# A change to a kernel

A Trainium2 kernel in raw Bass. Each change is traced through the code before it is run; then its result is given, and at the end why.

## The inputs

From the reference program:

~~~python
D_MODEL = 1024
BATCH = 1
SEQ = 512
DEPTH = 1
GDN_HEADS = 4
GDN_DK = 64
GDN_DV = 64
GDN_CONV = 4
GDN_CHUNK = 64
MOBA_HEADS = 4
MOBA_HD = 64
MOBA_BLOCK = 256
MOBA_TOPK = 3
MOBA_QCHUNK = 32
MLA_HEADS = 4
MLA_Q_LORA = 192
MLA_KV_LORA = 128
MLA_NOPE = 64
MLA_ROPE = 32
MLA_V = 64
MLA_QBLOCK = 128
ROPE_THETA = 10000.0
S5_GROUP = 16
S5_GROUPS = 16
S5_WIDTH = S5_GROUP * S5_GROUPS
S5_STATE = 64
D_FF = 2816
FFN_CONV = 3
EPS = 1e-6
GDN_W = GDN_HEADS * GDN_DV
MOBA_W = MOBA_HEADS * MOBA_HD
MLA_W = MLA_HEADS * MLA_V
D_MIX = GDN_W + MOBA_W + MLA_W + S5_WIDTH
SPLITS = (GDN_HEADS * GDN_DK, GDN_HEADS * GDN_DK, GDN_W, GDN_W, GDN_HEADS, GDN_HEADS,
          MOBA_W, MOBA_W, MOBA_W,
          MLA_Q_LORA, MLA_KV_LORA, MLA_ROPE,
          S5_WIDTH)
N_IN = sum(SPLITS)
kernel_name = 'hymba_style_hybrid_trunk'
~~~

The reference program's inputs, by name, type and shape:

~~~text
x: float32 [1, 512, 1024]
norm1_g: float32 [1, 1024]
w_in: float32 [1, 1024, 2408]
gdn_conv_w: float32 [1, 4, 768]
gdn_a_log: float32 [1, 4]
gdn_dt_bias: float32 [1, 4]
gdn_norm_g: float32 [1, 64]
mla_q_norm_g: float32 [1, 192]
mla_w_uq: float32 [1, 192, 384]
mla_kv_norm_g: float32 [1, 128]
mla_w_ukv: float32 [1, 128, 512]
s5_lam_re: float32 [1, 16, 64]
s5_lam_im: float32 [1, 16, 64]
s5_b_re: float32 [1, 16, 64, 16]
s5_b_im: float32 [1, 16, 64, 16]
s5_c_re: float32 [1, 16, 16, 64]
s5_c_im: float32 [1, 16, 16, 64]
s5_d: float32 [1, 16, 16]
s5_log_dt: float32 [1, 16]
s5_glu_w: float32 [1, 256, 256]
s5_glu_b: float32 [1, 256]
w_out: float32 [1, 1024, 1024]
norm2_g: float32 [1, 1024]
ffn_w_up: float32 [1, 1024, 5632]
ffn_conv_w: float32 [1, 3, 5632]
ffn_w_down: float32 [1, 2816, 1024]
final_norm_g: float32 [1024]
~~~

## The kernel

This version passes the check below. Parts that the changes do not touch are left out, as marked.

~~~python
import math
from contextlib import ExitStack
import numpy as np
import concourse.bass as bass
from concourse import mybir
F32 = mybir.dt.float32
F32R = mybir.dt.float32r
BF16 = mybir.dt.bfloat16
ALU = mybir.AluOpType
ACT = mybir.ActivationFunctionType
AX = mybir.AxisListType
P = 128
L = 512
TT = L // P
D = 1024
KD = D // P
H = 4
HD = 64
PAIRS = H // 2
CH = 64
NCH = L // CH
QLORA, KVLORA, ROPE, MLA_QK = 192, 128, 32, 96
G, GW, NS = 16, 16, 64
ST = G * NS // P
HALF = L // 2
DFF = 2816
JF = DFF // P
EPS = 1e-6
BIG = 1e30
ROUND = 1.5 * 2.0 ** 23
TWO_PI = (6.28125, 1.9350051879882812e-3, 3.0199159819567529e-7)
A_Q, A_K, A_V, A_Z, A_A, A_B, M_Q, M_K, M_V, C_Q, C_KV, C_KR, S_U = (
    0, 256, 512, 768, 1024, 1028, 1032, 1288, 1544, 1800, 1992, 2120, 2152)
PROJ = [
# ... lines 35 to 43 left out
LEVELS = 6
UNITS = 2 * H * TT
PN = {name: n for n, (name, _) in enumerate(PROJ)}
NPROJ = len(PROJ)
N_OUT0 = NPROJ
N_UP0 = N_OUT0 + KD
N_DOWN0 = N_UP0 + 2 * JF
RING = 4
RAW = 2
V_N1, V_N2, V_CONV, V_QN, V_KVN, V_GLUB, V_SD, V_GN, V_LRE, V_LIM, V_LDT, V_DTB, V_ALOG, V_ROWS = (
    0, 8, 16, 40, 42, 43, 45, 47, 48, 56, 64, 72, 73, 74)
_CONSTS = [("ident", 128), ("istack", 64), ("blockones", 128), ("ones", 128), ("dmask", 64),
# ... lines 56 to 61 left out
CONST_COLS = _at
def constants():
    c = np.zeros((P, CONST_COLS), np.float32)
    def put(name, a):
        c[:a.shape[0], CO[name]:CO[name] + a.shape[1]] = a
# ... lines 67 to 88 left out
    put("ropec", np.tile(np.concatenate([cos, cos]), (4, 1)))
    put("ropes", np.tile(np.concatenate([-sin, sin]), (4, 1)))
# ... lines 91 to 95 left out
def hybrid_trunk(nc, a):
    ctx = ExitStack()
    with ctx:
        def sb(name, shape, dt=F32):
            return ctx.enter_context(nc.sbuf_tensor(name, shape, dt))
        def sem(name):
            return ctx.enter_context(nc.semaphore(name))
# ... lines 103 to 118 left out
        FREE = nc.sbuf_bytes_remaining // 4 - 64
# ... lines 120 to 122 left out
        def take(name, n, at=None):
            start = top[0] if at is None else at
            if at is None:
                top[0] += n
            assert start + n <= FREE, (name, start + n, FREE)
            spans[name] = (start, n)
            return arena[:, start:start + n]
# ... lines 130 to 136 left out
        BD = {n: take("bd" + n, 2 * L).rearrange("p (c a i) -> p c a i", c=NCH, a=2) for n in bd_names}
        cp_names = ["DT", "X", "M1", "VP"]
        CP = {n: take("cp" + n, L).rearrange("p (c i) -> p c i", c=NCH) for n in cp_names}
# ... lines 140 to 147 left out
        work = [take(f"work{n}", L).rearrange("p (h t) -> p h t", h=2) for n in range(8)]
# ... lines 149 to 170 left out
        def works(n, m):
            at = spans[f"work{n}"][0]
            return arena[:, at:at + m * L]
# ... lines 174 to 185 left out
        ps = ctx.enter_context(nc.psum_tensor("ps", [P, 8 * L], F32))
        def bank(b, n=L):
            return ps[:, b * L:b * L + n]
# ... lines 189 to 201 left out
        w_used = sem("w_used")
# ... lines 203 to 274 left out
        unrot_prod = sem("s5_unrotated_products")
        xs_ready = sem("s5_states_ready")
# ... lines 277 to 304 left out
        up_tap = sem("up_first_tap")
        up_conv = sem("up_conv_done")
        up_silu = sem("up_silu_done")
        g_ready = sem("g_ready")
        g_h = sem("g_high_ready")
        g_l = sem("g_low_ready")
        down_done = sem("down_done")
# ... lines 312 to 314 left out
        def C(name, w=None, lo=0, hi=P, off=0):
            w = w or dict(_CONSTS)[name]
            return const[lo:hi, CO[name] + off:CO[name] + off + w]
# ... lines 318 to 325 left out
        def wk(t, slot, w=P):
            return t[:, slot, :].rearrange("p (k n) -> p k n", k=KD)[:, :, 0:w]
        def flat4(t):
            return t.rearrange("p c i -> p (c i)")[0:4, :]
# ... lines 330 to 334 left out
        z_ready = sem("z_silu_ready")
        gout_done = sem("gdn_output_ready")
        vp_ready = sem("beta_v_ready")
        s5mix_h = sem("s5_mix_high")
        attmix_h = sem("attention_mix_high")
        gmix_h = sem("gdn_mix_high")
        s5mix_l = sem("s5_mix_low")
        attmix_l = sem("attention_mix_low")
        gmix_l = sem("gdn_mix_low")
        y_ready_inv = sem("inverse_transposed_ready")
        out_done = sem("out_product_token_tile_done")
        down_done = sem("down_product_token_tile_done")
        mv_t = sem("moba_v_transposed")
        mv_ready = sem("moba_v_ready")
        HT_BANKS = [4, 5, 2, 3, 4, 5, 2, 3]
        YT = ps[0:64, 2 * L:4 * L].rearrange("p (c n) -> p c n", c=NCH)
        rA, rB, rC, rD = flat4(CP["X"]), flat4(CP["M1"]), moq[1][0:4, :], moq[0][0:4, :]
        def slot(n):
            return n % RING
        def arrived(n):
            extra = 16 * (len(PROJ[PN["misc"]][1]) - 1) if n % RAW == PN["misc"] % RAW and n >= PN["misc"] else 0
            return w_loaded[n % RAW], 16 * (n // RAW + 1) + extra
        EXTRA = [16 * (len(PROJ[PN["misc"]][1]) - 1) if r == PN["misc"] % RAW else 0 for r in range(RAW)]
        CONV_TILES = [PN[f"{t}{p}"] for p in range(PAIRS) for t in "qkv"]
        VALUE_TILES = [PN[f"mv{p}"] for p in range(PAIRS)]
# ... lines 360 to 365 left out
        copied = dict(freed_by)
        for p, n in enumerate(VALUE_TILES):
            freed_by[n] = (mv_ready, p + 1)
        mvT = gv[0]
        def blocks(t, c):
            return t[:, c].rearrange("p a i -> p (a i)")
        def flat(t):
            return t.rearrange("p c i -> p (c i)")
        def inverse_steps(p):
            levels = [(step, (p, l)) for l in range(1, LEVELS) for step in ("m1", "m2")]
            return [("m1", (p, 0))] + levels + [("yt", p), ("guw", p)]
        def recurrence(p):
            return [("grec", (p, c)) for c in range(NCH)] + [("gout", p), ("gouT", p)]
        def woven(chain, fill):
            out, done = [], 0
            for m, step in enumerate(chain):
                part = fill[len(fill) * m // len(chain):len(fill) * (m + 1) // len(chain)]
                if part:
                    out += part[0][0]
                out.append(step)
                for n, (before, after) in enumerate(part):
                    out += (before if n else []) + after
            return out
        def proj(*names):
            return [("proj", PN[n]) for n in names]
        ORDER = proj("q0", "k0") + [("table", 0)] + proj("v0") + [("silu", 0), ("gsq", 0)] + proj("misc")
# ... lines 392 to 408 left out
        MLA_BANKS = [5, 6, 7, 0, 1, 5, 6, 7]
        def head_of(u):
            return u // 16, (u // 4) % 4, u % 4
        SCALE = (HD ** -0.5, MLA_QK ** -0.5)
        MIX_BANK = 0
        def transposed_bank(u):
            return (7, 1)[u % 2]
# ... lines 416 to 418 left out
        VROW_DMAS = 14
# ... lines 420 to 422 left out
        def _(sp):
# ... lines 424 to 426 left out
            def load(n, r, dst, src):
                if n is not None and not (isinstance(n, int) and n < RAW):
                    sp.wait_ge(w_l, n - RAW + 1)
                sp.dma_start(dst, src).then_inc(w_loaded[r], 16)
            def load_proj(n):
                r = n % RAW
                for m, (at, col, width) in enumerate(PROJ[n][1]):
                    load(n if m == 0 else None, r, wk(w_raw, r)[:, :, at:at + width],
                         w_in_v[:, :, col:col + width])
            def load_out(k):
                load(N_OUT0 + k, (N_OUT0 + k) % RAW, w_raw[:, (N_OUT0 + k) % RAW, :], w_out_v[k])
            def load_up(i, b, e):
                load(N_UP0 + 4 * i + 2 * b + e, e, wk(w_raw, e),
                     w_up_v[:, :, bass.ds((2 * i + b) * P + e * DFF, P)])
            def load_down(k, r):
                load(N_DOWN0 + k, r, w_raw[:, r, :], w_dn_v[k])
# ... lines 443 to 448 left out
            for k in range(4):
                load_out(k)
            sp.wait_ge(xs_ready, 2 * ST)
            uq_v = a["mla_w_uq"][0].rearrange("r (h n) -> r h n", h=H)
            for k, r0, r1 in ((0, 0, P), (1, P, QLORA)):
# ... lines 454 to 466 left out
            for b in range(2):
                for e in range(2):
                    load_up(0, b, e)
            sp.wait_ge(w_used, N_UP0)
            sp.dma_start(fing, a["final_norm_g"].rearrange("(a n) -> a n", a=1).broadcast_to([P, D])).then_inc(s_fing, 16)
            with sp.Fori(1, JF // 2) as i:
# ... lines 473 to 484 left out
        def rotated_sum(pool, s):
            pool.wait_ge(rot_prod, s + 1)
            if s:
                pool.wait_ge(y_ps, s)
            pool.tensor_tensor(work[4], work[0], work[1], ALU.add).then_inc(rot_sum, 1)
            pool.tensor_tensor(work[5], work[2], work[3], ALU.subtract).then_inc(rot_sum, 1)
        @block.gpsimd
        def _(pool):
# ... lines 493 to 505 left out
            def low(n, r, s):
                pool.wait_ge(w_h, n + 1)
                pool.tensor_tensor(w_lo[:, s, :], w_raw[:, r, :], w_hi[:, s, :].bitcast(F32),
                                   ALU.subtract).then_inc(w_l, 1)
            def low_at(n):
                low(n, n % RAW, slot(n))
            pool.wait_ge(cleared, 4)
            pool.wait_ge(s_ldt, 16)
            pool.tensor_scalar(vrows[V_LDT:V_LDT + 8, :].rearrange("s (g n) -> s g n", g=2),
                               ldt[V_LDT:V_LDT + 8, :].unsqueeze(2).broadcast_to([ST, 2, NS]), 1.0, 0.0,
                               ALU.mult, ALU.add).then_inc(ldt_rows, 1)
            pool.wait_ge(ldt_rows, 1)
            for n in range(3):
                low_at(n)
            nxt = 3
            def v_blocks(p):
                pool.wait_ge(silu_done, 3 * (p + 1))
                if p:
                    pool.wait_ge(uw_ps, p)
                vv = gv[p].rearrange("p (c i) -> p c i", c=NCH)
                pool.wait_ge(bd_cleared, 1)
                for e in range(2):
                    pool.tensor_scalar(BD["Y"][64 * e:64 * e + 64, :, e, :], vv[64 * e:64 * e + 64], 1.0, 0.0,
                                       ALU.mult, ALU.add).then_inc(vbd_ready, 1)
                    pool.wait_ge(vbd_ready, 2 * p + e + 1)
            for step, arg in ORDER:
# ... lines 532 to 535 left out
                elif step == "gsq":
                    p = arg
                    if p:
                        pool.wait_ge(gkk_used, 4 * p)
                        pool.wait_ge(o_ps, NCH * p)
                    for m, (f, t) in enumerate((("DT", gq[p]), ("VP", gk[p]))):
                        pool.wait_ge(silu_done, 3 * p + m + 1)
                        pool.tensor_tensor(flat(CP[f]), t, t, ALU.mult).then_inc(gsq, 1)
                elif step == "gkk":
                    v_blocks(arg)
                elif step == "bu":
                    rotated_sum(pool, arg)
                elif step == "scan":
                    s = arg
                    pool.wait_ge(unrot_prod, s + 1)
                    pool.tensor_tensor(work[4], work[0], work[1], ALU.subtract).then_inc(xs_ready, 1)
                    pool.tensor_tensor(work[5], work[2], work[3], ALU.add).then_inc(xs_ready, 1)
            for n in range(nxt, N_UP0):
                low_at(n)
            with pool.Fori(0, JF // 2) as i:
                for b in range(2):
                    for e in range(2):
                        low(N_UP0 + 4 * i + 2 * b + e, e, 2 * b + e)
            with pool.Fori(0, 5) as i:
                for b in range(4):
                    low(N_DOWN0 + 4 * i + b, b % 2, b)
            for k in range(20, JF):
                low(N_DOWN0 + k, k % 2, k % 4)
        @block.scalar
        def _(act):
            chain = [0]
            def link(ins):
                chain[0] += 1
                ins.then_inc(act_step, 1)
                act.wait_ge(act_step, chain[0])
            act.wait_ge(vclear, 1)
            def row(r0, rows_n, src, c0=0, w=P):
                act.dma_start(vrows[r0:r0 + rows_n, c0:c0 + w], src).then_inc(s_vrows, 16)
# ... lines 574 to 587 left out
            row(V_ALOG, 1, a["gdn_a_log"], w=H)
            def use_ln_exp():
                act.preload_act_table_set("natural_log_exp_and_others")
            use_ln_exp()
# ... lines 592 to 596 left out
            link(act.activation(small[:, 4:8], small[:, 0:4], ACT.Ln, scale=1.0 / D, bias=fixed[:, 0:1]))
            act.activation(small[:, 4:8], small[:, 4:8], ACT.Exp, scale=-0.5).then_inc(xsq, 1)
            def high(n, r, s, where=None):
                sem_, val = where or arrived(n)
                act.wait_ge(sem_, val)
                if not (isinstance(n, int) and n < RING):
                    act.wait_ge(w_used, n - RING + 1)
                act.activation(w_hi[:, s, :], w_raw[:, r, :], ACT.Copy).then_inc(w_h, 1)
            def high_at(n):
                high(n, n % RAW, slot(n))
# ... lines 607 to 617 left out
            S = lambda k: s5p[:, k, :]
            act.activation(S(2), vec[:, V_LDT:V_LDT + 8], ACT.Exp).then_inc(s5_act, 1)
            act.wait_ge(s5_dve, 1)
            act.activation(S(9), S(3), ACT.Exp).then_inc(s5_act, 1)
            act.wait_ge(s5_dve, 2)
            act.activation(S(7), S(6), ACT.Sin).then_inc(s5_act, 1)
            act.activation(S(8), S(16), ACT.Sin).then_inc(s5_act, 1)
            def mix_high(pr):
                act.wait_ge(pv_done, 8 * (pr + 1))
                act.activation(hT_hi[:, 2 + pr, :], bank(MIX_BANK), ACT.Copy).then_inc(attmix_h, 1)
            nxt = 3
            COPY_TO = {"u0": su[0], "u1": su[1], "z0": gz[0], "z1": gz[1], "cq0": cq[0], "cq1": cq[1], "ckv": ckv,
                       "mq0": moq[0], "mq1": moq[1], "mk0": mok[0], "mk1": mok[1], "misc": misc}
            n_conv = 0
            for step, arg in ORDER:
# ... lines 633 to 665 left out
                elif step == "gnorm":
# ... lines 667 to 672 left out
                    act.activation(flat(CP["DT"]), flat(CP["DT"]), ACT.Exp, scale=-0.5,
                                   bias=fixed[:, 1:2]).then_inc(grn, 1)
                    act.activation(flat(CP["VP"]), flat(CP["VP"]), ACT.Exp, scale=-0.5).then_inc(grn, 1)
                elif step == "zsilu":
                    for z in range(PAIRS):
# ... lines 678 to 685 left out
                elif step == "rows" and arg == 0:
# ... lines 687 to 691 left out
                    use_ln_exp()
                    act.activation(small[0:4, 0:1], vec[0:4, V_ALOG:V_ALOG + 1], ACT.Exp).then_inc(row_act, 1)
                    link(act.activation(rB, rB, ACT.Exp, scale=-1.0))
                    act.activation(rB, rB, ACT.Ln, bias=fixed[0:4, 2:3]).then_inc(row_act, 1)
                elif step == "rows":
                    act.wait_ge(row_dve, 2)
                    act.activation(rB, rows[0:4, :], ACT.Exp).then_inc(row_act, 1)
                    act.activation(rows[96:100, :], rD, ACT.Exp).then_inc(row_act, 1)
                elif step == "gates":
                    p = arg
                    act.wait_ge(gbc, 2 * p + 1)
                    act.activation(flat(CP["M1"]), bank(2), ACT.Exp).then_inc(egam, 1)
                    act.activation(glast, bank(2).rearrange("p (c i) -> p c i", c=NCH)[:, :, CH - 1], ACT.Exp).then_inc(egam, 1)
                    act.wait_ge(gnormed, 2 * p + 2)
                    kk = gk[p].rearrange("p (c i) -> p c i", c=NCH)
# ... lines 707 to 711 left out
                    act.wait_ge(dt_arg, p + 1)
                    act.activation(flat(CP["DT"]), flat(CP["DT"]), ACT.Exp).then_inc(dt_ready, 1)
                elif step in ("m1", "yt"):
                    if step == "yt" or arg[1]:
                        act.wait_ge(yt_ps, LEVELS * (arg if step == "yt" else arg[0]) + (LEVELS if step == "yt" else arg[1]))
                        for e in range(2):
                            act.activation(BD["Y"][64 * e:64 * e + 64, :, e, :], YT[:, :, CH * e:CH * e + CH],
                                           ACT.Copy).then_inc(y_ready_inv, 1)
                elif step == "guw":
                    p = arg
                    act.wait_ge(uw_ps, p + 1)
                    act.activation(flat(CP["VP"]), bank(4), ACT.Copy).then_inc(u_ready, 1)
                    act.activation(BD["KN"].rearrange("p c a i -> p (c a i)"), ps[:, 2 * L:4 * L], ACT.Copy).then_inc(wt_ready, 1)
                elif step == "gout":
                    p = arg
                    act.wait_ge(o_ps, NCH * (p + 1))
                    act.activation(flat(CP["M1"]), bank(2), ACT.Square).then_inc(o_sq, 1)
                    act.wait_ge(o_sum, p + 1)
                    link(act.activation(onorm[:, 1], onorm[:, 0], ACT.Ln, scale=1.0 / HD, bias=fixed[:, 0:1]))
                    act.activation(onorm[:, 1], onorm[:, 1], ACT.Exp, scale=-0.5).then_inc(o_fac, 1)
                elif step == "glu" and arg == 0:
                    act.preload_act_table(ACT.Gelu_apprx_tanh)
                    for f in range(2):
                        act.wait_ge(yd_ready, f + 1)
                        act.activation(su[f], su[f], ACT.Gelu_apprx_tanh).then_inc(gelu_ready, 1)
                elif step == "glu":
                    act.preload_act_table(ACT.Sigmoid)
                    for f in range(2):
                        act.wait_ge(glu_ps, f + 1)
                        act.activation(work[f].rearrange("p h t -> p (h t)"), bank(5 + f), ACT.Sigmoid,
                                       bias=vec[:, V_GLUB + f:V_GLUB + f + 1]).then_inc(glu_sig, 1)
                    act.wait_ge(w_used, NPROJ)
                    for f in range(2):
                        act.wait_ge(mix_tmp, f + 1)
                        act.activation(hT_hi[:, 6 + f, :], su[f], ACT.Copy).then_inc(s5mix_h, 1)
                elif step == "gmix":
                    p = arg
                    act.wait_ge(gout_done, p + 1)
                    act.wait_ge(w_used, NPROJ)
                    act.activation(hT_hi[:, p, :], gz[p], ACT.Copy).then_inc(gmix_h, 1)
                elif step == "mla" and arg == 0:
# ... lines 753 to 766 left out
                    link(act.activation(mrs[1], bank(6), ACT.Ln, scale=1.0 / KVLORA, bias=fixed[:, 0:1]))
                    act.activation(mrs[0], mrs[0], ACT.Exp, scale=-0.5).then_inc(mla_rn, 1)
                    act.activation(mrs[1], mrs[1], ACT.Exp, scale=-0.5).then_inc(mla_rn, 1)
                elif step == "mla" and arg == 1:
                    for pair in range(2):
# ... lines 772 to 779 left out
                        act.activation(k96[0:64, 2 * pair, :], bank(b)[0:64], ACT.Copy).then_inc(mla_ev, 1)
                        act.activation(k96[0:64, 2 * pair + 1, :], bank(b)[64:128], ACT.Copy).then_inc(mla_ev, 1)
                    act.wait_ge(krot, 1)
                    for h in range(1, H):
                        act.activation(k96[64:96, h, :], k96[64:96, 0, :], ACT.Copy).then_inc(kcopy, 1)
                    for m in range(2):
                        act.wait_ge(mla_ps, 7 + m)
                        act.activation(mlav[:, 2 * m:2 * m + 2, :].rearrange("p t n -> p (t n)"), bank(MLA_BANKS[6 + m]),
                                       ACT.Copy).then_inc(mla_ev, 1)
                elif step == "att_s":
                    u = arg
                    if u < 0:
                        act.preload_act_table(ACT.Exp)
                        act.wait_ge(w_l, N_OUT0 + RAW + 2)
                    if u + 1 < UNITS:
                        m, h, t = head_of(u + 1)
                        act.wait_ge(sc_max, u + 2)
                        if u >= 1:
                            act.wait_ge(pT_ps, u)
                        act.activation(prob[(u + 1) % 2][:, 0:P * (t + 1)], bank(5 + (u + 1) % 2, P * (t + 1)), ACT.Exp,
                                       bias=smx[:, 1, u + 1:u + 2], scale=SCALE[m],
                                       accum_out=smx[:, 2, u + 1:u + 2]).then_inc(p_exp, 1)
                elif step == "att_t":
                    u = arg
                    if 0 <= u < UNITS:
# ... lines 805 to 814 left out
            def up_split(i, b):
                for e in range(2):
                    n = N_UP0 + 4 * i + 2 * b + e
                    high(n, e, 2 * b + e, (w_loaded[e], 16 * (N_UP0 // 2 + 2 * i + b + 1) + EXTRA[e]))
            up_split(0, 0)
            use_ln_exp()
            def token_norm(t, ready, squared, col):
                act.wait_ge(ready, t + 1)
                act.activation(junk, x_sb[:, t, :], ACT.Square, accum_out=stat[:, col + t:col + t + 1]).then_inc(squared, 1)
                act.wait_ge(squared, 2 * t + 1)
                link(act.activation(stat[:, col + 4 + t:col + 5 + t], stat[:, col + t:col + t + 1], ACT.Ln,
                                    scale=1.0 / D, bias=fixed[:, 0:1]))
                act.activation(stat[:, col + 4 + t:col + 5 + t], stat[:, col + 4 + t:col + 5 + t], ACT.Exp,
                               scale=-0.5).then_inc(squared, 1)
            act.wait_ge(w_used, N_UP0 - 1)
            for t in range(TT):
                token_norm(t, x2_ready, x2_sq, 0)
# ... lines 832 to 834 left out
            def up_evac(i, b):
                j = 2 * i + b
                act.wait_ge(w_used, N_UP0 + 2 * j + 2)
                if not (isinstance(j, int) and j < 2):
                    act.wait_ge(g_ready, j - 1)
                for e in range(2):
                    act.activation(conv[2 * b + e], bank(2 * b + e), ACT.Copy,
                                   scale=taps[:, 2, e * JF + j, :]).then_inc(up_tap, 1)
                act.wait_ge(up_conv, 2 * j + 1)
                act.activation(conv[2 * b], conv[2 * b], ACT.Silu).then_inc(up_silu, 1)
            act.preload_act_table(ACT.Silu)
# ... lines 846 to 848 left out
            up_evac(0, 1)
            up_split(1, 1)
            up_evac(1, 0)
            with act.Fori(2, JF // 2) as i:
                up_split(i, 0)
                up_evac(i - 1, 1)
                up_split(i, 1)
                up_evac(i, 0)
            def g_high(k, s):
                act.activation(hT_hi[:, s, :], g_sb[:, k, :], ACT.Copy).then_inc(g_h, 1)
            for k in range(2):
                high(N_DOWN0 + k, k, k, (w_loaded[k], 16 * (N_DOWN0 // 2 + 1) + EXTRA[k]))
            up_evac(JF // 2 - 1, 1)
            act.wait_ge(w_used, N_DOWN0)
            for k in range(4):
                if k == 0:
                    act.wait_ge(g_ready, JF)
                g_high(k, k)
                if k >= 2:
                    high(N_DOWN0 + k, k % 2, k, (w_loaded[k % 2], 16 * (N_DOWN0 // 2 + k // 2 + 1) + EXTRA[k % 2]))
            with act.Fori(1, 5) as i:
                for b in range(4):
                    act.wait_ge(w_used, N_DOWN0 + 4 * i + b - RING + 1)
                    g_high(4 * i + b, b)
                    high(N_DOWN0 + 4 * i + b, b % 2, b,
                         (w_loaded[b % 2], 16 * (N_DOWN0 // 2 + 2 * i + b // 2 + 1) + EXTRA[b % 2]))
            for k in range(20, JF):
                act.wait_ge(w_used, N_DOWN0 + k - RING + 1)
                g_high(k, k % 4)
                high(N_DOWN0 + k, k % 2, k % 4, (w_loaded[k % 2], 16 * (N_DOWN0 // 2 + k // 2 + 1) + EXTRA[k % 2]))
            use_ln_exp()
            for t in range(TT):
                token_norm(t, x3_ready, x3_sq, 8)
        @block.vector
        def _(dve):
            chain = [0]
            def link(ins):
                chain[0] += 1
                ins.then_inc(dve_step, 1)
                dve.wait_ge(dve_step, chain[0])
            S = lambda k: s5p[:, k, :]
# ... lines 890 to 894 left out
            dve.wait_ge(vec_t, 3)
            dve.tensor_copy(taps[:].rearrange("p t j a -> p (t j a)"), bank(3, 6 * JF)).then_inc(vec_r, 1)
            dve.wait_ge(xsq, 1)
            for t in range(TT):
                dve.tensor_scalar(x_sb[:, t, :], x_sb[:, t, :], small[:, 4 + t:5 + t], None, ALU.mult).then_inc(xn, 1)
            dve.wait_ge(vec_r, 1)
            for k in range(KD):
                dve.wait_ge(hT_h, k + 1)
                dve.scalar_tensor_tensor(hT_lo[:, k, :], bank(HT_BANKS[k]), vec[:, V_N1 + k:V_N1 + k + 1],
                                         hT_hi[:, k, :].bitcast(F32), ALU.mult, ALU.subtract).then_inc(hT_l, 1)
            dve.tensor_scalar(S(0), vec[:, V_LRE:V_LRE + 8], -1e-4, None, ALU.min)
            link(dve.tensor_copy(S(1), vec[:, V_LIM:V_LIM + 8]))
# ... lines 907 to 916 left out
            link(dve.scalar_tensor_tensor(S(16), S(6), -1.0, S(6), ALU.mult, ALU.max))
            dve.tensor_scalar(S(16), S(16), -1.0, math.pi / 2, ALU.mult, ALU.add).then_inc(s5_dve, 1)
            link(dve.tensor_tensor(S(12), S(0), S(0), ALU.mult))
            link(dve.tensor_tensor(S(13), S(1), S(1), ALU.mult))
# ... lines 921 to 964 left out
            def conv_taps(p, j, m, n):
                dst = (gq, gk, gv)[j][p]
                dve.wait_ge(conv0, m + 1)
                for tap, back in ((2, 1), (1, 2), (0, 3)):
                    col = V_CONV + 6 * tap + 2 * j + p
                    ins = dve.scalar_tensor_tensor(dst[:, back:], bank(n % 2)[:, 0:L - back], vec[:, col:col + 1],
                                                   dst[:, back:], ALU.mult, ALU.add)
                    if back < 3:
                        link(ins)
                ins.then_inc(conv_done, 1)
            def y_plus_d(f):
                dve.wait_ge(y_ps, 4 * f + 4)
                dve.scalar_tensor_tensor(su[f], su[f], vec[:, V_SD + f:V_SD + f + 1], bank(7), ALU.mult,
                                         ALU.add).then_inc(yd_ready, 1)
            def mix_low(pr):
                dve.wait_ge(attmix_h, 1 + pr)
                dve.tensor_tensor(hT_lo[:, 2 + pr, :], bank(MIX_BANK), hT_hi[:, 2 + pr, :].bitcast(F32),
                                  ALU.subtract).then_inc(attmix_l, 1)
            def tokc(q, p, e=None):
                v = tok if e is None else tok[64 * e:64 * e + 64]
                return v[:, :, q, p:p + 1].broadcast_to([P if e is None else 64, NCH, CH])
            def half(t, e):
                return t[64 * e:64 * e + 64]
            def ps3(b):
                return bank(b).rearrange("p (c i) -> p c i", c=NCH)
            n_conv = 0
            n_state = 0
            for step, arg in ORDER:
# ... lines 993 to 1008 left out
                elif step == "rows" and arg == 0:
# ... lines 1010 to 1020 left out
                    dve.tensor_tensor(rD.rearrange("p (c i) -> p c i", c=NCH), gam[:, :, CH - 1:CH].broadcast_to([4, NCH, CH]),
                                      gam, ALU.subtract).then_inc(row_dve, 1)
                elif step == "rows":
                    dve.wait_ge(row_act, 5)
                    dve.tensor_tensor(rows[64:68, :], rC, rB, ALU.mult).then_inc(row_dve, 1)
                elif step == "gates":
# ... lines 1027 to 1038 left out
                    dve.scalar_tensor_tensor(CP["DT"], CP["DT"], 0.0, C("dmask").unsqueeze(1).broadcast_to([P, NCH, CH]),
                                             ALU.min, ALU.add).then_inc(dt_arg, 1)
                    for e in range(2):
                        dve.tensor_tensor(half(BD["QD"], e)[:, :, e, :], half(gq[p], e).rearrange("p (c i) -> p c i", c=NCH),
# ... lines 1043 to 1066 left out
                elif step == "m1":
# ... lines 1068 to 1071 left out
                    if l == 0:
                        dve.wait_ge(m1_ready, LEVELS * p + 1)
                        dve.tensor_tensor(CP["X"], istack.unsqueeze(1).broadcast_to([P, NCH, CH]), CP["M1"],
                                          ALU.subtract).then_inc(x_ready, 1)
                elif step == "m2":
                    p, l = arg
                    dve.wait_ge(m2_ps, (LEVELS - 1) * p + l)
                    dve.tensor_tensor(CP["X"], CP["X"], ps3(4), ALU.subtract).then_inc(x_ready, 1)
                elif step == "grec":
                    p, c = arg
                    if c:
                        dve.wait_ge(ws_ps, 7 * p + c)
                        dve.wait_ge(u_ready, p + 1)
                        dve.tensor_tensor(vnew[:, c % 2, :], CP["VP"][:, c, :], bank(4, HD), ALU.subtract).then_inc(vnew_ready, 1)
                    if c < NCH - 1:
                        dve.wait_ge(kv_ps, 7 * p + c + 1)
# ... lines 1088 to 1090 left out
                                dve.wait_ge(o_ps, NCH * p)
                            dve.tensor_copy(state[:, 0, :], kv).then_inc(state_ready, 1)
                        else:
                            dve.wait_ge(o_ps, NCH * p + c)
                            dve.scalar_tensor_tensor(state[:, c % 2, :], state[:, 1 - c % 2, :], glast[:, c:c + 1], kv,
                                                     ALU.mult, ALU.add).then_inc(state_ready, 1)
                        n_state += 1
                        dve.wait_ge(state_ready, n_state)
                elif step == "gout":
                    p = arg
                    dve.wait_ge(o_sq, p + 1)
                    dve.reduce_sum(onorm[:, 0], CP["M1"], axis=AX.X).then_inc(o_sum, 1)
                    dve.wait_ge(o_fac, p + 1)
                    for e in range(2):
                        dve.tensor_tensor(half(BD["QD"], e)[:, :, e, :], half(ps3(2), e),
                                          half(onorm, e)[:, 1, :].unsqueeze(2).broadcast_to([64, NCH, HD]),
                                          ALU.mult).then_inc(o_norm, 1)
                elif step == "gouT":
                    p = arg
                    dve.wait_ge(oT_ps, p + 1)
                    dve.wait_ge(z_ready, p + 1)
                    dve.scalar_tensor_tensor(gz[p], bank(4), vec[:, V_GN:V_GN + 1], gz[p], ALU.mult,
                                             ALU.mult).then_inc(gout_done, 1)
                elif step == "bu":
                    s = arg
                    dve.wait_ge(bu_ps, s + 1)
                    if s:
                        dve.wait_ge(xs_ready, 2 * s)
                    c2 = cosT[:, s:s + 1, :].broadcast_to([P, 2, HALF])
                    s2 = sinT[:, s:s + 1, :].broadcast_to([P, 2, HALF])
# ... lines 1121 to 1124 left out
                    dve.tensor_tensor(work[2], bui, c2, ALU.mult)
                    dve.tensor_tensor(work[3], bur, s2, ALU.mult).then_inc(rot_prod, 1)
                elif step == "scan":
                    s = arg
                    mag = S(9)[:, s:s + 1].broadcast_to([P, HALF])
                    for e in range(2):
                        dve.wait_ge(rot_sum, 2 * s + 1 + e)
                        dve.tensor_tensor_scan(work[6 + e][:, 0, :], mag, work[4 + e][:, 0, :], 0.0, ALU.mult, ALU.add).then_inc(dve_step, 1)
                        chain[0] += 1
                    dve.wait_ge(dve_step, chain[0])
# ... lines 1135 to 1138 left out
                    dve.scalar_tensor_tensor(s5c[:, 2:3], wr, ce, s5c[:, 0:1], ALU.mult, ALU.subtract)
                    link(dve.scalar_tensor_tensor(s5c[:, 3:4], wr, se, s5c[:, 1:2], ALU.mult, ALU.add))
                    for e in range(2):
                        ins = dve.tensor_tensor_scan(work[6 + e][:, 1, :], mag, work[4 + e][:, 1, :], s5c[:, 2 + e:3 + e],
                                                     ALU.mult, ALU.add)
                    link(ins)
                    c2 = cosT[:, s:s + 1, :].broadcast_to([P, 2, HALF])
                    s2 = sinT[:, s:s + 1, :].broadcast_to([P, 2, HALF])
                    dve.tensor_tensor(work[0], work[6], c2, ALU.mult)
                    dve.tensor_tensor(work[1], work[7], s2, ALU.mult)
                    dve.tensor_tensor(work[2], work[6], s2, ALU.mult)
                    dve.tensor_tensor(work[3], work[7], c2, ALU.mult).then_inc(unrot_prod, 1)
                    if s == ST // 2:
                        y_plus_d(0)
                elif step == "glu" and arg == 0:
                    y_plus_d(1)
                elif step == "glu":
                    dve.wait_ge(w_used, NPROJ)
                    dve.wait_ge(glu_ps, 2)
                    for f in range(2):
                        dve.wait_ge(glu_sig, f + 1)
                        dve.tensor_tensor(su[f], su[f], work[f].rearrange("p h t -> p (h t)"), ALU.mult).then_inc(mix_tmp, 1)
                    for f in range(2):
                        dve.wait_ge(mix_tmp, f + 1)
                        dve.wait_ge(s5mix_h, f + 1)
                        dve.tensor_tensor(hT_lo[:, 6 + f, :], su[f], hT_hi[:, 6 + f, :].bitcast(F32), ALU.subtract).then_inc(s5mix_l, 1)
                elif step == "gmix":
                    p = arg
                    dve.wait_ge(gout_done, p + 1)
                    dve.wait_ge(gmix_h, p + 1)
                    dve.tensor_tensor(hT_lo[:, p, :], gz[p], hT_hi[:, p, :].bitcast(F32), ALU.subtract).then_inc(gmix_l, 1)
                elif step == "mla" and arg == 0:
                    for m, (t, g, f) in enumerate(((cq[0], V_QN, mrs[0]), (cq[1][0:64], V_QN + 1, mrs[0][0:64]), (ckv, V_KVN, mrs[1]))):
                        dve.wait_ge(mla_rn, 1 if m < 2 else 2)
                        n_ = t.shape[0]
                        dve.scalar_tensor_tensor(t, t, vec[0:n_, g:g + 1], f, ALU.mult, ALU.mult).then_inc(mla_n, 1)
                elif step == "mla" and arg == 1:
# ... lines 1176 to 1183 left out
                    link(dve.tensor_tensor(rope2[0:32], misc[32:64], C("ropes", lo=32, hi=64), ALU.mult))
                    dve.tensor_tensor(k96[64:96, 0, :], rope1[0:32], rope2[0:32], ALU.add).then_inc(krot, 1)
                elif step == "att_s":
                    u = arg
# ... lines 1188 to 1199 left out
                elif step == "att_t":
                    if arg % 8 == 0 and arg > 0:
                        mix_low(arg // 8 - 1)
            def summed(t, done, all_done):
                if t < TT - 1:
                    dve.wait_ge(done, t + 1)
                else:
                    dve.wait_ge(w_used, all_done)
                for hf in range(2):
                    xs = x_sb[:, t, L * hf:L * hf + L]
                    ins = dve.tensor_tensor(xs, xs, bank(2 * t + hf), ALU.add)
                return ins
            def normed(t):
                dve.wait_ge(x2_ready, t + 1)
                dve.wait_ge(x2_sq, 2 * t + 2)
                dve.tensor_scalar(norm2[:, t, :], x_sb[:, t, :], stat[:, 4 + t:5 + t], None, ALU.mult).then_inc(n2_ready, 1)
# ... lines 1216 to 1222 left out
            for k in range(KD):
                dve.wait_ge(h2_h, k + 1)
                dve.scalar_tensor_tensor(hT_lo[:, k, :], bank(k), vec[:, V_N2 + k:V_N2 + k + 1],
                                         hT_hi[:, k, :].bitcast(F32), ALU.mult, ALU.subtract).then_inc(h2_l, 1)
            def up(i, b):
                j = 2 * i + b
                for e in range(2):
                    t = conv[2 * b + e]
                    dve.wait_ge(up_tap, 2 * j + e + 1)
                    dve.scalar_tensor_tensor(t[:, 1:], bank(2 * b + e)[:, 0:L - 1], taps[:, 1, e * JF + j, :], t[:, 1:],
                                             ALU.mult, ALU.add).then_inc(up_mid, 1)
                    dve.wait_ge(up_mid, 2 * j + e + 1)
                    dve.scalar_tensor_tensor(t[:, 2:], bank(2 * b + e)[:, 0:L - 2], taps[:, 0, e * JF + j, :], t[:, 2:],
                                             ALU.mult, ALU.add).then_inc(up_conv, 1)
                dve.wait_ge(up_conv, 2 * j + 2)
                dve.wait_ge(up_silu, j + 1)
                dve.tensor_tensor(g_sb[:, j, :], conv[2 * b], conv[2 * b + 1], ALU.mult).then_inc(g_ready, 1)
            with dve.Fori(0, JF // 2) as i:
                for b in range(2):
                    up(i, b)
            def g_low(k, s):
                dve.wait_ge(g_h, k + 1)
                dve.tensor_tensor(hT_lo[:, s, :], g_sb[:, k, :], hT_hi[:, s, :].bitcast(F32), ALU.subtract).then_inc(g_l, 1)
            dve.wait_ge(g_ready, JF)
            with dve.Fori(0, 5) as i:
                for b in range(4):
                    g_low(4 * i + b, b)
            for k in range(20, JF):
                g_low(k, k % 4)
            dve.wait_ge(s_fing, 16)
            def final(t):
                dve.wait_ge(x3_sq, 2 * t + 2)
                dve.scalar_tensor_tensor(x_sb[:, t, :], x_sb[:, t, :], stat[:, 12 + t:13 + t], fing, ALU.mult,
                                         ALU.mult).then_inc(y_ready, 1)
            for t in range(TT):
                summed(t, down_done, N_DOWN0 + JF).then_inc(x3_ready, 1)
                if t:
                    final(t - 1)
            final(TT - 1)
        @block.tensor
        def _(pe):
            def mm(out, lhsT, rhs, start=True, stop=True):
                return pe.matmul(out, lhsT, rhs, start=start, stop=stop)
# ... lines 1266 to 1273 left out
            for k in range(KD):
# ... lines 1275 to 1281 left out
                ins.then_inc(hT_t, 1)
            def split_products(out, lhs, rhs, first, last):
                ins = None
                for m, (l_, r_) in enumerate(((0, 0), (1, 0), (0, 1))):
                    ins = mm(out, lhs[l_], rhs[r_], start=first and m == 0, stop=last and m == 2)
                return ins
            def weights(s, cols=slice(0, D)):
                return w_hi[:, s, cols], w_lo[:, s, cols]
            def project(n):
                s = slot(n)
                pe.wait_ge(w_l, n + 1)
                if n >= 2:
                    pe.wait_ge(*freed_by[n - 2])
                for k in range(KD):
                    if n == 0:
                        pe.wait_ge(hT_l, k + 1)
                    ins = split_products(bank(n % 2), weights(s, slice(P * k, P * k + P)),
                                         (hT_hi[:, k, :], hT_lo[:, k, :]), k == 0, k == KD - 1)
                ins.then_inc(w_used, 1)
            def col(b, c, w=CH):
                return ps[:, b * L + w * c:b * L + w * c + w]
            def s5_y(s):
                pe.wait_ge(xs_ready, 2 * s + 2)
                if s == 4:
                    pe.wait_ge(yd_ready, 1)
                if s == 0:
                    pe.wait_ge(bc_ready, 3)
                q = 32 * (s % 4)
                out = ps[q:q + 32, 7 * L:8 * L]
                mm(out, ct[:, 0, s, :], work[4].rearrange("p h t -> p (h t)"), True, False)
                mm(out, ct[:, 1, s, :], work[5].rearrange("p h t -> p (h t)"), False, True).then_inc(y_ps, 1)
            def inverse_transposed(p, l):
                pe.wait_ge(x_ready, LEVELS * p + l + 1)
                if l == 0:
                    pe.wait_ge(vp_ready, p + 1)
                for c in range(NCH):
                    ins = pe.transpose(YT[:, c, :], CP["X"][:, c], ident)
                ins.then_inc(yt_ps, 1)
# ... lines 1320 to 1515 left out
                    def pv(u):
                        m, h, t = head_of(u)
                        pe.wait_ge(pT_ready, u + 1)
                        if u % 8 == 0 and u:
                            pe.wait_ge(attmix_l, u // 8)
                        e = h % 2
                        v_ = mov if m == 0 else mlav
                        out = ps[64 * e:64 * e + 64, MIX_BANK * L + P * t:MIX_BANK * L + P * t + P]
                        for k in range(t + 1):
                            ins = mm(out, v_[:, k, HD * h:HD * h + HD], probT[u % 2][:, k, :], k == 0, k == t)
                        ins.then_inc(pv_done, 1)
# ... lines 1527 to 1534 left out
                            pe.wait_ge(pT_ready, u - 1)
                        for k in range(t + 1):
                            at = transposed_bank(u) * L + P * k
                            ins = pe.transpose(ps[:, at:at + P], prob[u % 2][:, P * k:P * k + P], ident)
                        ins.then_inc(pT_ps, 1)
                        if u + 2 < UNITS:
                            score(u + 2)
                        if u:
                            pv(u - 1)
                    else:
                        pv(UNITS - 1)
            def tokens_out(k, s, left, first, last, done):
                for t in range(TT):
                    tk = slice(P * t, P * t + P)
                    for hf in range(2):
                        ins = split_products(bank(2 * t + hf), (hT_hi[:, left, tk], hT_lo[:, left, tk]),
                                             weights(s, slice(L * hf, L * hf + L)), first, last)
                    if last and t < TT - 1:
                        ins.then_inc(done, 1)
                ins.then_inc(w_used, 1)
            pe.wait_ge(s5mix_l, 2)
            pe.wait_ge(attmix_l, 4)
            pe.wait_ge(gmix_l, PAIRS)
            for k in range(KD):
                pe.wait_ge(w_l, N_OUT0 + k + 1)
                tokens_out(k, slot(N_OUT0 + k), k, k == 0, k == KD - 1, out_done)
            pe.wait_ge(x2_ready, TT)
            pe.wait_ge(n2_ready, TT)
            for k in range(KD):
                for t in range(TT):
                    ins = pe.transpose(ps[:, k * L + P * t:k * L + P * t + P], norm2[:, t, P * k:P * k + P], ident)
                ins.then_inc(h2_t, 1)
            def up(i, b):
                for e in range(2):
                    n = N_UP0 + 4 * i + 2 * b + e
                    pe.wait_ge(w_l, n + 1)
                    if not isinstance(i, int):
                        pe.wait_ge(up_conv, 4 * i + 2 * b + e - 3)
                    for k in range(KD):
                        if isinstance(i, int) and i == b == e == 0:
                            pe.wait_ge(h2_l, k + 1)
                        ins = split_products(bank(2 * b + e), weights(2 * b + e, slice(P * k, P * k + P)),
                                             (hT_hi[:, k, :], hT_lo[:, k, :]), k == 0, k == KD - 1)
                    ins.then_inc(w_used, 1)
            for b in range(2):
                up(0, b)
            with pe.Fori(1, JF // 2) as i:
                for b in range(2):
                    up(i, b)
            def down(k, s):
                pe.wait_ge(w_l, N_DOWN0 + k + 1)
                pe.wait_ge(g_l, k + 1)
                tokens_out(k, s, s, isinstance(k, int) and k == 0, isinstance(k, int) and k == JF - 1, down_done)
            for k in range(4):
                down(k, k)
            with pe.Fori(1, 5) as i:
                for b in range(4):
                    down(4 * i + b, b)
            for k in range(20, JF):
                down(k, k % 4)
_INS = ["x", "norm1_g", "w_in", "gdn_conv_w", "gdn_a_log", "gdn_dt_bias", "gdn_norm_g", "mla_q_norm_g",
        "mla_w_uq", "mla_kv_norm_g", "mla_w_ukv", "s5_lam_re", "s5_lam_im", "s5_b_re", "s5_b_im",
        "s5_c_re", "s5_c_im", "s5_d", "s5_log_dt", "s5_glu_w", "s5_glu_b", "w_out", "norm2_g",
        "ffn_w_up", "ffn_conv_w", "ffn_w_down", "final_norm_g"]
def kernel(**inputs):
# ... lines 1600 to 1605 left out
    for name in _INS:
        arr = _np.ascontiguousarray(inputs[name])
        arrays[f"in_{name}"] = arr
        aps[name] = nc.dram_tensor(f"in_{name}", arr.shape, _mybir.dt.from_np(arr.dtype), kind="ExternalInput").ap()
    arrays["constants"] = constants()
    aps["constants"] = nc.dram_tensor("constants", (P, CONST_COLS), F32, kind="ExternalInput").ap()
    aps["out"] = nc.dram_tensor("out", (1, L, D), F32, kind="ExternalOutput").ap()
# ... lines 1613 to 1616 left out
~~~

## The check

Each version is built for the chip and then run in the instruction-level simulator with its race detector on. The run must end, and the outputs must be finite and agree with the reference within bounds. A version can fail by a data race, a semaphore race, a deadlock, NaN or inf, wrong values, a read of memory that it has not written, or a refusal by the build. The simulator fills memory that was never written with NaN and refuses most reads of bytes that still belong to an earlier tile. The race detector takes semaphore waits and drains, with what follows from them, as order. Queue order serves between TensorE's matmuls and transposes, except in the row-tile case below; on another engine it does not order a compute instruction's write after an earlier compute instruction's read, whatever the distance. It also counts as data races, when nothing orders them, two engines on one PSUM bank and 32-partition quadrant, reads included; two matmuls from different row tiles of one tiling mode into one bank and quadrant; and two Pool instructions in which different Q7 cores both read or both write the same 16 partitions, the cores being counted from each operand's start partition. A wait on an engine's compute instruction covers its earlier compute instructions. Most reads of SBUF or PSUM bytes last written under another tensor's name are refused, padding included.

## Change 1, to the kernel above

~~~diff
--- before.py
+++ after.py
@@ -344,6 +344,7 @@
         y_ready_inv = sem("inverse_transposed_ready")
         out_done = sem("out_product_token_tile_done")
         down_done = sem("down_product_token_tile_done")
+        h2_used = sem("h2_tile_used")
         mv_t = sem("moba_v_transposed")
         mv_ready = sem("moba_v_ready")
         HT_BANKS = [4, 5, 2, 3, 4, 5, 2, 3]
@@ -375,7 +376,7 @@
             levels = [(step, (p, l)) for l in range(1, LEVELS) for step in ("m1", "m2")]
             return [("m1", (p, 0))] + levels + [("yt", p), ("guw", p)]
         def recurrence(p):
-            return [("grec", (p, c)) for c in range(NCH)] + [("gout", p), ("gouT", p)]
+            return [("grec", (p, c)) for c in range(NCH)] + [("gout", p), ("gfac", p), ("gouT", p)]
         def woven(chain, fill):
             out, done = [], 0
             for m, step in enumerate(chain):
@@ -545,11 +546,6 @@
                     v_blocks(arg)
                 elif step == "bu":
                     rotated_sum(pool, arg)
-                elif step == "scan":
-                    s = arg
-                    pool.wait_ge(unrot_prod, s + 1)
-                    pool.tensor_tensor(work[4], work[0], work[1], ALU.subtract).then_inc(xs_ready, 1)
-                    pool.tensor_tensor(work[5], work[2], work[3], ALU.add).then_inc(xs_ready, 1)
             for n in range(nxt, N_UP0):
                 low_at(n)
             with pool.Fori(0, JF // 2) as i:
@@ -726,6 +722,8 @@
                     p = arg
                     act.wait_ge(o_ps, NCH * (p + 1))
                     act.activation(flat(CP["M1"]), bank(2), ACT.Square).then_inc(o_sq, 1)
+                elif step == "gfac":
+                    p = arg
                     act.wait_ge(o_sum, p + 1)
                     link(act.activation(onorm[:, 1], onorm[:, 0], ACT.Ln, scale=1.0 / HD, bias=fixed[:, 0:1]))
                     act.activation(onorm[:, 1], onorm[:, 1], ACT.Exp, scale=-0.5).then_inc(o_fac, 1)
@@ -789,7 +787,7 @@
                 elif step == "att_s":
                     u = arg
                     if u < 0:
-                        act.preload_act_table(ACT.Exp)
+                        use_ln_exp()
                         act.wait_ge(w_l, N_OUT0 + RAW + 2)
                     if u + 1 < UNITS:
                         m, h, t = head_of(u + 1)
@@ -858,14 +856,15 @@
                 act.activation(hT_hi[:, s, :], g_sb[:, k, :], ACT.Copy).then_inc(g_h, 1)
             for k in range(2):
                 high(N_DOWN0 + k, k, k, (w_loaded[k], 16 * (N_DOWN0 // 2 + 1) + EXTRA[k]))
+            for k in range(4):
+                act.wait_ge(g_ready, k + 1)
+                act.wait_ge(h2_used, k + 1)
+                g_high(k, k)
             up_evac(JF // 2 - 1, 1)
-            act.wait_ge(w_used, N_DOWN0)
             for k in range(4):
-                if k == 0:
-                    act.wait_ge(g_ready, JF)
-                g_high(k, k)
                 if k >= 2:
                     high(N_DOWN0 + k, k % 2, k, (w_loaded[k % 2], 16 * (N_DOWN0 // 2 + k // 2 + 1) + EXTRA[k % 2]))
+            act.wait_ge(g_ready, JF)
             with act.Fori(1, 5) as i:
                 for b in range(4):
                     act.wait_ge(w_used, N_DOWN0 + 4 * i + b - RING + 1)
@@ -1100,6 +1099,8 @@
                     p = arg
                     dve.wait_ge(o_sq, p + 1)
                     dve.reduce_sum(onorm[:, 0], CP["M1"], axis=AX.X).then_inc(o_sum, 1)
+                elif step == "gfac":
+                    p = arg
                     dve.wait_ge(o_fac, p + 1)
                     for e in range(2):
                         dve.tensor_tensor(half(BD["QD"], e)[:, :, e, :], half(ps3(2), e),
@@ -1148,6 +1149,9 @@
                     dve.tensor_tensor(work[1], work[7], s2, ALU.mult)
                     dve.tensor_tensor(work[2], work[6], s2, ALU.mult)
                     dve.tensor_tensor(work[3], work[7], c2, ALU.mult).then_inc(unrot_prod, 1)
+                    dve.wait_ge(unrot_prod, s + 1)
+                    dve.tensor_tensor(work[4], work[0], work[1], ALU.subtract).then_inc(xs_ready, 1)
+                    dve.tensor_tensor(work[5], work[2], work[3], ALU.add).then_inc(xs_ready, 1)
                     if s == ST // 2:
                         y_plus_d(0)
                 elif step == "glu" and arg == 0:
@@ -1237,14 +1241,18 @@
                 dve.wait_ge(up_conv, 2 * j + 2)
                 dve.wait_ge(up_silu, j + 1)
                 dve.tensor_tensor(g_sb[:, j, :], conv[2 * b], conv[2 * b + 1], ALU.mult).then_inc(g_ready, 1)
-            with dve.Fori(0, JF // 2) as i:
+            with dve.Fori(0, JF // 2 - 1) as i:
                 for b in range(2):
                     up(i, b)
+            up(JF // 2 - 1, 0)
             def g_low(k, s):
                 dve.wait_ge(g_h, k + 1)
                 dve.tensor_tensor(hT_lo[:, s, :], g_sb[:, k, :], hT_hi[:, s, :].bitcast(F32), ALU.subtract).then_inc(g_l, 1)
+            for k in range(4):
+                g_low(k, k)
+            up(JF // 2 - 1, 1)
             dve.wait_ge(g_ready, JF)
-            with dve.Fori(0, 5) as i:
+            with dve.Fori(1, 5) as i:
                 for b in range(4):
                     g_low(4 * i + b, b)
             for k in range(20, JF):
@@ -1568,19 +1576,23 @@
                 for e in range(2):
                     n = N_UP0 + 4 * i + 2 * b + e
                     pe.wait_ge(w_l, n + 1)
-                    if not isinstance(i, int):
+                    if not isinstance(i, int) or i:
                         pe.wait_ge(up_conv, 4 * i + 2 * b + e - 3)
                     for k in range(KD):
                         if isinstance(i, int) and i == b == e == 0:
                             pe.wait_ge(h2_l, k + 1)
                         ins = split_products(bank(2 * b + e), weights(2 * b + e, slice(P * k, P * k + P)),
                                              (hT_hi[:, k, :], hT_lo[:, k, :]), k == 0, k == KD - 1)
+                        if isinstance(i, int) and i == JF // 2 - 1 and b == e == 1 and k < 4:
+                            ins.then_inc(h2_used, 1)
                     ins.then_inc(w_used, 1)
             for b in range(2):
                 up(0, b)
-            with pe.Fori(1, JF // 2) as i:
+            with pe.Fori(1, JF // 2 - 1) as i:
                 for b in range(2):
                     up(i, b)
+            for b in range(2):
+                up(JF // 2 - 1, b)
             def down(k, s):
                 pe.wait_ge(w_l, N_DOWN0 + k + 1)
                 pe.wait_ge(g_l, k + 1)
~~~

### Trace

1. The hunks, in diff order.
- A new semaphore `h2_used`.
- `recurrence` gains a step `("gfac", p)` between `gout` and `gouT`.
- Pool loses its `scan` step, which wrote `work[4]`, `work[5]` and incremented `xs_ready`.
- ACT splits `gout`: the Square stays, and the Ln/Exp on `onorm` move to `gfac`.
- ACT at `att_s`, u<0, loads the ln/exp set instead of asking for Exp.
- ACT tail: `g_high(0..3)` moves ahead of `up_evac(10, 1)`. The `w_used` N_DOWN0 wait goes, and the g_ready JF wait moves.
- DVE splits `gout` in the same way.
- DVE `scan` gains the two combines.
- DVE tail: the up loop covers i=0..9, then `up(10, 0)`, `g_low(0..3)`, `up(10, 1)`, and g_low for 4..21.
- PE: up(10, b) is peeled, its `up_conv` wait is kept for nonzero int i, and `h2_used` is incremented for k<4 at b=e=1.

2. The scan combines on DVE. `unrot_prod` reaches s+1 on the last of four products, and DVE waits for it, so `work[0..3]` are complete. The old contents of `work[4]` were read by the scans: the second pair ends in `link(ins)`, whose wait covers the earlier scans. PE's read of step s-1 is covered because Pool's `rotated_sum` waits `y_ps` s before writing, and DVE waits `rot_sum` 2s+1 and 2s+2. For s=0 there is no step s-1 for PE to have read. For s=7 `xs_ready` ends at 16, which equals SP's `2 * ST`. Two SBUF inputs at full partitions are legal on DVE. Closed.

3. Can Pool overwrite `work[4]` for s+1 before DVE has combined s? Pool waits `rot_prod` s+2, which comes from the DVE bu step. That step first waits `xs_ready` 2(s+1), an increment now made by DVE itself. Both reads and writes of step s are therefore complete. `xs_ready` now has a single incrementing engine, so no mixed increments arise.

4. The `gfac` split. ACT squares bank 2 into `CP["M1"]`, DVE reduces and increments `o_sum`, ACT computes the factor at `gfac` and increments `o_fac`, then DVE multiplies bank 2 into `BD["QD"]`. The counts p+1 are unchanged, and both engines meet the steps in the same order. Filler may now sit between gout and gfac. The ORDER lines and PE's matching steps are left out, so whether filler touches bank 2 cannot be settled from the print.

5. ACT table. The Trainium skill's ScalarE page says `natural_log_exp_and_others` holds both exp and ln, so the attention Exp finds its entry. Nothing wrong there.

6. PE peel. JF//2 = 11, so the Fori covers i=1..9 and then i=10. With int i=10 the condition `not isinstance(i, int) or i` is true, and the waits are `up_conv` 37, 38 for b=0 and 39, 40 for b=1. DVE's `up(9, 1)` (j=19) brings the count to 40. At i=0 the waits are absent, as before. `h2_used` goes on the third product of k=0..3 and `w_used` on k=7, which are different instructions.

7. Does the moved g_high overwrite operands still in use? `h2_used` k+1 means that the last reader of `hT_hi[:, k]` and `hT_lo[:, k]` has finished. The skill's TensorE page says matmuls complete in program order, so earlier readers are done as well. `g_low(k)` waits `g_h` k+1 and inherits this. The source `g_sb[k]` is covered by `g_ready` k+1, at most 4. Safe for SBUF.

8. Deadlock in the tail? ACT runs `up_split(10,1)`, `up_evac(10,0)`, high for N_DOWN0+0 and +1 (waits `w_used` N_DOWN0-3 and N_DOWN0-2, both given by PE's up(10,0)), then g_high. PE reaches up(10,1) with `up_conv` 40 already given. DVE after `up(10,0)` waits `g_h`, which needs only PE and ACT. `up_evac(10,1)` waits `w_used` N_DOWN0 and `g_ready` 20, both reachable. No cycle.

9. PSUM banks in the tail. `up(10, 1)` on PE writes banks 2 and 3. Their readers are ACT's `up_evac(10,1)` (`bank(2 * b + e)`, b=1) and DVE's `up(10,1)`, which reads `bank(2 * b + e)[:, 0:L - 1]` and `[:, 0:L - 2]`. PE then goes to `down(0, 0)`, where `tokens_out` writes `bank(2 * t + hf)`: t=0 gives banks 0 and 1, t=1 gives banks 2 and 3. Does a wait hold this write behind those readers?

10. The waits in down(0) are `w_l` N_DOWN0+1 and `g_l` 1.
- `w_l` N_DOWN0+1 needs Pool's low of N_DOWN0, which needs ACT's `high(N_DOWN0)`. ACT issues that before `up_evac(10, 1)`.
- `g_l` 1 comes from `g_low(0, 0)`, now ahead of DVE's `up(10, 1)`. It needs `g_h` 1, which ACT gives before `up_evac(10, 1)`.

Neither reaches the last tile's readers. In the old order g_low followed `dve.wait_ge(g_ready, JF)`, so `g_l` 1 implied that every bank read was done. That implication is gone, and `tokens_out` has no wait of its own.

11. Banks 0 and 1 are covered: `g_low(0)` follows `up(10, 0)` on DVE, whose final product waits `up_conv` 42 and `up_silu` 21, and ACT's reads precede those. Banks 2 and 3 are not. ACT still runs g_high 1..3 before the evacuation, and DVE must do g_low 1..3 before its taps. PE needs only `w_l` N_DOWN0+1 and `g_l` 1, then six products into banks 0 and 1, before its start=True product into bank 2. `down(1)` waits `g_l` 2 and `w_l` N_DOWN0+2, both also early. Only k=2 requires ACT's later `high`, which is too late to protect the first writes.

12. Weighing. The write of banks 2 and 3 by down(0) is unordered with ACT's and DVE's reads of the last up tile, on all four quadrants. It is a write-after-read race and a possible PSUM bank conflict. Wrong g values for j=21 could follow, but the race detector would report the unordered pair first. The unseen gfac filler is a smaller risk and would most likely be the same class. The forecast is a data race in the hand-over from up to down.

Verdict before the run: it fails with a data race (chance of passing: 4 in 100).

### Result

The version failed with a data race.

~~~text
PsumBankConflict: PSUM bank conflict (core 0): Activation READ(ps) and the earlier PE WRITE(ps) both use PSUM bank 2, partitions 0-31, and nothing orders them: the earlier instruction is PE instruction #2585 and engine Activation is only synchronized with PE instructions through #2578.
Prior Instruction I-4767 :  PE Matmult out=[dt.float32@ps_set+1024:[[4096, 128], [1, 512]]] in=[dt.float32r@w_hi_set:[[4096, 128], [1, 512]], dt.float32r@hT_hi_set+128:[[4096, 128], [1, 128]]] start_tensor_calc=True stop_tensor_calc=False tile_size=(128, 128) tile_position=(0, 0) 
Current Instruction I-1202 : ACT Activation wait:S[g_ready]>=20 out=[dt.float32@arena_set+12288:[[27024, 128], [1, 512]]] in=[dt.float32@ps_set+1024:[[4096, 128], [1, 512]], 0, dt.float32@taps_set+109:[[132, 128], [1, 1]], 0] func=ActivationFunctionType.Copy  update:S[up_first_tap]++1
~~~

## Trying a fix

Step 11 found it. PE #2578 is the last up product; #2579–#2584 fill banks 0 and 1, and #2585 starts bank 2. Activation's read is j=21, e=0: taps offset 109 = 2·44+21. PE needs `up_conv` 44, which covers DVE's taps and, through `up_tap`, ACT's copies.

~~~diff
--- before.py
+++ after.py
@@ -1598,4 +1598,5 @@
                 pe.wait_ge(g_l, k + 1)
                 tokens_out(k, s, s, isinstance(k, int) and k == 0, isinstance(k, int) and k == JF - 1, down_done)
+            pe.wait_ge(up_conv, 2 * JF)
             for k in range(4):
                 down(k, k)
~~~

DVE raises `up_conv` to 44 after the last tap on bank 3, and `up_tap` puts ACT's copies earlier, so no reader of banks 2 and 3 remains. No cycle arises: the last evacuation needs only PE's finished up products, `g_ready` 20 and the early `g_h`/`g_l` steps, none of which needs down. The early `g_high` and `g_low` stay. A later hidden fault in the down ring is the remaining risk; its printed counts agree. Chance of passing: 92 in 100.

The patched version passed the check.

The run confirms the cure: `up_conv` 44 orders down behind the last readers; the patched version was not run on a chip. The wait adds more order than needed: tiles t=0, 2 and 3 are held too, and that overlap is given up. A wait before t=1 in `down(0, 0)` alone would do. It would free t=0, while t=2 and 3 would stay behind t=1 in PE's queue. `tokens_out` also serves the out product, which runs before any `up_conv`, so the wait must not apply there. The forecast's "needs only" is false: ACT's `high` waits `w_loaded`, and its Silu waits `up_conv` 43; neither needs down. The SP lines that order these loads are left out, and for them the run that ended bears this out.

## Why change 1 failed

The deciding rule is the check's: two engines on one PSUM bank and quadrant must be ordered, reads included. The Trainium skill's PSUM page says that the chip does not arbitrate, raises PSUM_COLLISION, and that colliding reads mostly return wrong data. Before the change, `wait_ge(g_ready, JF)` ahead of `g_high` on ACT and `g_low` on DVE protected these banks. A late reader could also find down sums in place of up sums. Chip behaviour here is not run.

The trace in hindsight. The trace forecast the right failure, by the right cause; steps 9 to 11 decided it.

Step 11 is false in "Only k=2 requires ACT's later `high`": the loop has `if k >= 2`, so k=3 needs one as well, and so do the later tiles in `act.Fori(1, 5)`. The finding does not depend on it.

Step 8 is false in "which needs only PE and ACT": before `g_high`, ACT's `high` waits `w_loaded` from SP's loads, PE's `up(10, 1)` waits Pool's `w_l`, and `g_high` waits DVE's own earlier `g_ready`. None of these waits for a later DVE step of the tail, so its answer of no cycle stands.

The trace's other deciding counts hold: `up_conv` waits 37 to 40 in step 6, `w_used` N_DOWN0-3 and N_DOWN0-2 in step 8, and 42 and 21 for banks 0 and 1 in step 11.

Step 4 left the gfac filler open on unprinted lines. The patched version keeps that split and passes, which settles it for the check, as it does the moved scan combines and the absence of a deadlock.

To carry over. When the first steps of a next phase are hoisted ahead of the previous phase's last evacuation, list every PSUM bank and quadrant the next phase's first matmuls write, and find for each a wait that follows its last ACT and DVE accesses; a whole-phase wait that was removed or moved may have been the only one.
